# A change to a kernel

A Trainium2 kernel in Tile. Each change is traced through the code before it is run; then its result is given, and at the end why.

## The inputs

From the reference program:

~~~python
D_MODEL = 1024
BATCH = 1
SEQ = 512
DEPTH = 2
CHUNK = 64
N_META = 16
N_A_LAYERS = DEPTH // 2
N_B_LAYERS = DEPTH - N_A_LAYERS
D_RNN = 3 * D_MODEL // 2
N_LRU_BLOCKS = 16
LRU_BLOCK = D_RNN // N_LRU_BLOCKS
LRU_C = 8.0
CONV_A_WIDTH = 4
N_FOX_HEADS = 16
FOX_HEAD_DIM = D_MODEL // N_FOX_HEADS
Q_BLOCK = 128
D_FF = ((8 * D_MODEL // 3 + 255) // 256) * 256
CONV_F_WIDTH = 3
DN_ALPHA = (2 * DEPTH) ** 0.25
DN_BETA = (8 * DEPTH) ** -0.25
LN_EPS = 1e-5
kernel_name = "yoco_rglru_fox_convffn_deepnorm"
_drawn_inputs = setup_inputs
def setup_inputs(seed: int = 0) -> dict:
    key = jax.random.key(seed)
    ks = jax.random.split(key, 24)
    f32 = jnp.float32
    d = D_MODEL
    def nrm(k, shape, scale):
        return jax.random.normal(k, shape, f32) * scale
    u = jax.random.uniform(ks[9], (N_A_LAYERS, D_RNN), f32, 0.9, 0.999)
    a0 = u ** (1.0 / LRU_C)
    lam = jnp.log(a0) - jnp.log1p(-a0)
    kv_w = jnp.concatenate([
        nrm(ks[11], (d, d), d ** -0.5),
        nrm(ks[12], (d, d), d ** -0.5 * DN_BETA),
        nrm(ks[13], (d, N_FOX_HEADS), d ** -0.5),
    ], axis=1)
    return {
        "x": nrm(ks[0], (BATCH, SEQ, d), 1.0),
        "meta": nrm(ks[1], (N_META, d), 1.0),
        "a_w_in": nrm(ks[2], (N_A_LAYERS, d, 2 * D_RNN), d ** -0.5),
        "a_conv_w": nrm(ks[3], (N_A_LAYERS, CONV_A_WIDTH, D_RNN), CONV_A_WIDTH ** -0.5),
        "a_conv_b": nrm(ks[4], (N_A_LAYERS, D_RNN), 0.02),
        "a_w_r": nrm(ks[5], (N_A_LAYERS, N_LRU_BLOCKS, LRU_BLOCK, LRU_BLOCK), LRU_BLOCK ** -0.5),
        "a_b_r": nrm(ks[6], (N_A_LAYERS, D_RNN), 0.02),
        "a_w_i": nrm(ks[7], (N_A_LAYERS, N_LRU_BLOCKS, LRU_BLOCK, LRU_BLOCK), LRU_BLOCK ** -0.5),
        "a_b_i": nrm(ks[8], (N_A_LAYERS, D_RNN), 0.02),
        "a_lambda": lam,
        "a_w_out": nrm(ks[10], (N_A_LAYERS, D_RNN, d), D_RNN ** -0.5 * DN_BETA),
        "kv_w": kv_w,
        "kv_f_b": jax.random.uniform(ks[14], (N_FOX_HEADS,), f32, 1.0, 4.0),
        "b_w_in": nrm(ks[15], (N_B_LAYERS, d, 2 * d), d ** -0.5),
        "b_w_out": nrm(ks[16], (N_B_LAYERS, d, d), d ** -0.5 * DN_BETA),
        "f_w_in": nrm(ks[17], (DEPTH, d, 2 * D_FF), d ** -0.5),
        "f_conv_w": nrm(ks[18], (DEPTH, CONV_F_WIDTH, 2 * D_FF), CONV_F_WIDTH ** -0.5),
        "f_conv_b": nrm(ks[19], (DEPTH, 2 * D_FF), 0.02),
        "f_w_out": nrm(ks[20], (DEPTH, D_FF, d), D_FF ** -0.5 * DN_BETA),
        "ln1_g": 1.0 + nrm(ks[21], (DEPTH, d), 0.02),
        "ln1_b": nrm(ks[22], (DEPTH, d), 0.02),
        "ln2_g": 1.0 + nrm(ks[23], (DEPTH, d), 0.02),
        "ln2_b": nrm(jax.random.fold_in(key, 99), (DEPTH, d), 0.02),
    }
def setup_inputs(seed=0):
    import zlib
    import numpy as np
    out = dict(_drawn_inputs(seed))
    spreads = {}
    factors = {'a_b_r': 64.0,
     'a_b_i': 58.895,
     'kv_f_b': 166.704,
     'f_conv_b': 6.282,
     'kv_w': 3.006,
     'b_w_in': 4.486,
     'b_w_out': 3.584}
    for name, (base, spread) in spreads.items():
        noise = np.random.default_rng([zlib.crc32(name.encode()), seed]).standard_normal(out[name].shape)
        drawn = base * np.exp(spread * noise) if base else spread * noise
        out[name] = __import__('jax').numpy.asarray(drawn.astype(out[name].dtype))
    for name, factor in factors.items():
        out[name] = (out[name] * factor).astype(out[name].dtype)
    return out
~~~

## The kernel

This version passes the check below. Parts that the changes do not touch are left out, as marked.

~~~python
import math
from contextlib import ExitStack
import concourse.bass as bass
import concourse.tile as tile
from concourse import mybir
from concourse._compat import with_exitstack
F32 = mybir.dt.float32
F32R = mybir.dt.float32r
AF = mybir.ActivationFunctionType
ALU = mybir.AluOpType
AX = mybir.AxisListType
D, SEQ, META = 1024, 512, 16
T = SEQ + META
RNN, FF, HEADS, HD = 1536, 2816, 16, 64
KD, KR, KF = D // 128, RNN // 128, FF // 128
ALPHA = 4.0 ** 0.25
EPS = 1e-5
PAD = 4
SLOT = PAD + T
NG, NL = 45, 3
AHEAD, EARLY, URGENT = 50, 200, 200
BEFORE = "g0 g0 g1 g1"
SUMMED = "p1 p1"
STARTED = "p1 p1 v1"
PLAN = [
    "v1 v1 v1", "v1 p2 p2 p2", "p2 g2 g2", "p3 p3 p3 p3", "g3 g3 g4", "p4 p4 p4 p4", "v2 v2 v2 v2", "v2 g4 p5 p5",
    "p5 p5 g5 g5", "p6 p6 p6 p6", "v3 v3 v3 v3", "v3 p7 p7 p7", "p7 g6 g6 g7", "g7 e e e", "e e e e", "e e e"]
LRU_W = 960
LRU_AT = {"00": 0, "11": 128, "22": 256, "2": 384, "1": 416, "mid": 544, "12": 672, "10": 704, "mid lo": 832}
P_ACW, P_ACB, P_BR, P_BI, P_LAM = 0, 48, 60, 72, 84
P_FC = 96
P_LN = P_FC + 2 * 4 * 44
NPRM = P_LN + 2 * 4 * 8
class Slot:
    def __init__(self, ap):
        self.f, self.r = ap.bitcast(F32), ap.bitcast(F32R)
class Memory:
    def __init__(self, pool, n, name):
        self.pool, self.idle, self.count, self.name = pool, list(range(n)), 0, name
    def take(self, dtype):
        p = Place()
        p.owner, p.i = self, self.idle.pop(0)
        self.count += 1
        p.ap = self.pool.tile([128, 2 * SLOT], dtype, tag=f"{self.name}{p.i}", bufs=1, name=f"{self.name}_{self.count}")
        p.slots = [Slot(p.ap[:, :SLOT]), Slot(p.ap[:, SLOT:])]
        return p
class Place:
    def __getitem__(self, j):
        return self.slots[j]
    def free(self):
        self.owner.idle.append(self.i)
@with_exitstack
def trunk(ctx: ExitStack, tc: tile.TileContext, d, out):
    nc = tc.nc
    const = ctx.enter_context(tc.tile_pool(name="const", bufs=1))
    psum = ctx.enter_context(tc.tile_pool(name="psum", bufs=1, space=bass.MemoryType.PSUM))
    mem, loads = Memory(const, NG, "g"), Memory(const, NL, "l")
    turn, reserved = [0], set()
    def fresh_bank(i):
        return psum.tile([128, 512], F32, tag=f"b{i}", bufs=1, name="bank")
    def bank():
        while turn[0] % 8 in reserved:
            turn[0] += 1
        turn[0] += 1
        return fresh_bank((turn[0] - 1) % 8)
    prm = const.tile([128, NPRM], F32, name="prm")
    cst = const.tile([128, 272], F32, name="cst")
    small = const.tile([128, 176], F32, name="small")
    ones = const.tile([128, 128], F32, name="ones")
    fb = const.tile([128, HEADS], F32, name="fb")
    ident, tri = cst[:, 0:128], cst[:, 128:256]
    eps = small[:, 36:37]
    def col(i):
        return prm[:, i:i + 1]
    line, late = [None], [None]
    def kept(x, engine):
        if line[0]:
            tc.stamp_issue_order_token(x.ins, line[0] + engine)
        return x
    def tt(eng, o, a, b, op):
        return kept(eng.tensor_tensor(o, a, b, op=op), "v" if eng is nc.vector else "p")
    def stt(o, a, s, b, op0, op1):
        return kept(nc.vector.scalar_tensor_tensor(o, in0=a, scalar=s, in1=b, op0=op0, op1=op1), "v")
    def act(o, i, f, order=None, **k):
        x = nc.scalar.activation(o, i, f, **k)
        if order:
            tc.stamp_issue_order_token(x.ins, order)
            return x
        return kept(x, "a")
    def in_line(f):
        def run(*a, **k):
            line[0] = "norm"
            x = f(*a, **k)
            line[0] = None
            return x
        return run
    class Weights:
        def __init__(self, ap, per=8, width=128):
            self.ap, self.per, self.width = ap, per, width
            self.live = {}
        def get(self, i):
            n = i // self.per
            if n not in self.live:
                w = self.per * self.width
                raw, hi, lo = loads.take(F32), mem.take(F32R), mem.take(F32R)
                with tc.high_priority(EARLY):
                    nc.sync.dma_start(raw.ap[:, :w], self.ap[n])
                with tc.high_priority(AHEAD):
                    line[0] = late[0]
                    kept(nc.scalar.copy(hi.ap[:, :w], raw.ap[:, :w]), "a")
                    tt(nc.vector, lo.ap[:, :w], raw.ap[:, :w], hi.ap[:, :w].bitcast(F32), ALU.subtract)
                    line[0] = None
                raw.free()
# ... lines 114 to 117 left out
        def ahead(self, n):
            for i in range(n):
                self.get(i * self.per)
        def drop(self, upto):
            for n in sorted(self.live):
                if (n + 1) * self.per <= upto:
                    for p in self.live.pop(n):
                        p.free()
    def mm(ps, w, x, first, last):
        nc.tensor.matmul(ps, lhsT=w, rhs=x, start=first, stop=last)
    def turned(ps, x):
        nc.tensor.transpose(ps, x, ident[:x.shape[0], :x.shape[0]])
    def project(ps, W, base, xs, cols, n=None, k0=0, between={}):
        n = n or len(xs)
        for k, x in enumerate(xs, k0):
            if k in between:
                between[k]()
            wh, wl = W.get(base + k)
            xh, xl = x[0].r[:, cols], x[1].r[:, cols]
            mm(ps, wh, xh, k == 0, False)
            mm(ps, wh, xl, False, False)
            mm(ps, wl, xh, False, k == n - 1)
    def project_all(units, xs, between={}):
        n = len(xs)
        for k, x in enumerate(xs):
            if k in between:
                between[k]()
            for ps, W, base, cols in units:
                project(ps, W, base, [x], cols, n, k)
    def split(p, src, cols, rows=slice(0, 128), func=AF.Copy, **k):
        act(p[0].r[rows, cols], src, AF.Copy)
        tt(nc.vector, p[1].r[rows, cols], src, p[0].f[rows, cols], ALU.subtract)
    def split_half(p, src, cols):
        act(p[0].r[:, cols], src, AF.Copy, scale=0.5)
        stt(p[1].r[:, cols], src, 0.5, p[0].f[:, cols], ALU.mult, ALU.subtract)
    def tok(a, n):
        return slice(PAD + a, PAD + a + n)
    A = slice(PAD, SLOT)
    nc.vector.memset(ones, 1.0 / D)
    nc.vector.memset(eps, EPS)
    act(small[:, 37:38], eps, AF.Sigmoid)
    warm = fresh_bank(7)
    for _ in range(11):
        nc.tensor.matmul(warm[:, 0:128], lhsT=ones, rhs=ones, start=True, stop=True)
    xs, x32 = [], [mem.take(F32) for _ in range(KD // 2)]
    W_rec0, W_rec = Weights(d["w_rec0"], per=3), Weights(d["w_rec"])
    for k in range(KD):
        p = mem.take(F32R)
        for s in (p[0], p[1]):
            nc.gpsimd.memset(s.f[:, :PAD], 0.0)
        xs.append(p)
    for k in range(KD):
# ... lines 170 to 177 left out
    def log1p_series(o, e, t1, t2):
        nc.vector.tensor_scalar(t1, e, 2.0, None, op0=ALU.add)
        nc.vector.reciprocal(t2, t1)
        tt(nc.vector, t1, e, t2, ALU.mult)
        tt(nc.vector, t2, t1, t1, ALU.mult)
        nc.vector.tensor_scalar(o, t2, 1.0 / 15.0, None, op0=ALU.mult)
        for n in (13, 11, 9, 7, 5, 3):
            stt(o, o, 1.0 / n, t2, ALU.add, ALU.mult)
        stt(o, o, 1.0, t1, ALU.add, ALU.mult)
        nc.vector.tensor_scalar(o, o, 2.0, None, op0=ALU.mult)
    m8, p4 = small[:, 0:12], small[:, 12:24]
    def decay_rates():
        lam = prm[:, P_LAM:P_LAM + KR]
        w0, w1, w2, w3 = (small[:, 40 + 12 * i:52 + 12 * i] for i in range(4))
        act(w0, lam, AF.Abs)
        act(w0, w0, AF.Exp, scale=-1.0)
        log1p_series(w3, w0, w1, w2)
        nc.vector.tensor_scalar(w1, lam, -1.0, 0.0, op0=ALU.mult, op1=ALU.max)
        tt(nc.vector, w1, w1, w3, ALU.add)
        nc.vector.tensor_scalar(m8, w1, -8.0, None, op0=ALU.mult)
        nc.vector.tensor_scalar(p4, w1, 4.0, None, op0=ALU.mult)
        nc.sync.dma_start(cst, d["cst"])
        nc.sync.dma_start(fb, d["fb"])
    class Norm:
        def __init__(self, old, old32, halves, layer, which, tail, keep=True, last=False):
            self.old, self.old32, self.halves, self.tail, self.keep, self.last = old, old32, halves, tail, keep, last
            self.base = P_LN + (layer * 4 + which * 2) * 8
            self.rp, self.banks = None, {}
        def r(self, m, c):
            return self.rp[m // 2][m % 2].f[:, c]
        def add(self, m, h, ps, first, final):
            t0, n = self.halves[h]
            c = tok(t0, n)
            if self.rp is None:
                self.rp = self.old32 or [mem.take(F32) for _ in range(KD // 2)]
            r = self.r(m, c)
            early = KD - self.tail
            if final and m >= early:
                in_line(self.late)(m, h, c, ps[:, :n])
                return
            if first and self.old32:
                stt(r, self.old32[m // 2][m % 2].f[:, c], ALPHA, ps[:, :n], ALU.mult, ALU.add)
            elif first:
                hi, lo = self.old[m].slots
                stt(r, lo.f[:, c], ALPHA, ps[:, :n], ALU.mult, ALU.add)
                stt(r, hi.f[:, c], ALPHA, r, ALU.mult, ALU.add)
            else:
                tt(nc.vector, r, r, ps[:, :n], ALU.add)
            if not final:
                return
            if m == 0 and h == 0:
                self.S, self.Q, self.X = mem.take(F32), mem.take(F32), mem.take(F32)
            S, s = self.S[0].f[:, c], self.S[1].f[:, c]
            if m == 1:
                tt(nc.gpsimd, S, self.r(0, c), r, ALU.add)
            elif 1 < m < early:
                tt(nc.vector if m == early - 1 else nc.gpsimd, S, S, r, ALU.add)
        def sum(self, m, h, ps):
            t0, n = self.halves[h]
            r = self.r(m, tok(t0, n))
            tt(nc.vector, r, r, ps[:, :n], ALU.add)
        def late(self, m, h, c, ps):
            r, S = self.r(m, c), self.S[0].f[:, c]
            tt(nc.vector, r, r, ps, ALU.add)
            tt(nc.vector, S, S, r, ALU.add)
            self.square(m, h, c)
        @in_line
        def center(self, h, first):
            t0, n = self.halves[h]
            c = tok(t0, n)
            early = KD - self.tail
            S, s = self.S[0].f[:, c], self.S[1].f[:, c]
            mean = bank()[:, :n]
            mm(mean, ones, S, True, True)
            act(s, mean, AF.Copy, scale=KD / early)
            stt(S, s, -float(early), S, ALU.mult, ALU.add)
            for k in range(early):
                tt(nc.vector, self.r(k, c), self.r(k, c), s, ALU.subtract)
                self.square(k, h, c)
            for k in range(early, KD):
                r = self.r(k, c)
                if not first:
                    tt(nc.vector, r, r, s, ALU.subtract)
                elif self.old32:
                    stt(r, self.old32[k // 2][k % 2].f[:, c], ALPHA, s, ALU.mult, ALU.subtract)
                else:
                    hi, lo = self.old[k].slots
                    stt(r, lo.f[:, c], ALPHA, s, ALU.mult, ALU.subtract)
                    stt(r, hi.f[:, c], ALPHA, r, ALU.mult, ALU.add)
            act(small[:, 38:39], self.X[1].f[:, c.start:c.start + 1], AF.Sqrt)
        def square(self, m, h, c):
            r, q = self.r(m, c), self.Q[0].f[:, c]
            e = nc.vector if m >= KD - self.tail else nc.gpsimd
            if m == 0:
                act(q, r, AF.Square)
            else:
                x = (self.X[0], self.X[1], self.Q[1])[m % 3].f[:, c]
                act(x, r, AF.Square)
                tt(e, q, q, x, ALU.add)
        def its_bank(self, i, h):
            if self.last or h == 0:
                b = bank()
                self.banks[i] = (turn[0] - 1) % 8
                return b
            return fresh_bank(self.banks[i])
        def sums(self, h, parts, first, last):
            c = tok(*self.halves[h])
            if first:
                self.sum_banks = [self.its_bank(i, h)[:, :self.halves[h][1]] for i in range(2)]
            for ps, x in zip(self.sum_banks, parts):
                mm(ps, ones, x.f[:, c], first, last)
        @in_line
        def measure(self, h, parts=None):
            c = tok(*self.halves[h])
            self.sums(h, parts or (self.S[0], self.Q[0]), not parts, True)
            self.shift, q = self.sum_banks
            v, w = self.Q[0].f[:, c], self.X[0].f[:, c]
            act(w, self.shift, AF.Square)
            act(self.S[1].f[:, c], self.shift, AF.Copy)
            pass
            tt(nc.vector, v, q, w, ALU.subtract)
            act(v, v, AF.Sqrt, bias=eps)
        open = None
        def spread(self, h, new):
            chunk = in_line(self.chunk)
            yield in_line(self.begin)(h)
            for m in range(KD):
                yield chunk(h, m, new)
            yield in_line(self.lows)()
        def begin(self, h):
            v = self.Q[0].f[:, tok(*self.halves[h])]
            pass
            kept(nc.vector.reciprocal(v, v), "v")
            self.shifted(h, range(KD))
        def shifted(self, h, ms):
            t0, n = self.halves[h]
            c = tok(t0, n)
            for m in ms:
                r = self.r(m, c)
                if m < (4 if self.last else 3):
                    tt(nc.vector, r, r, self.shift, ALU.subtract)
                else:
                    tt(nc.gpsimd, r, r, self.S[1].f[:, c], ALU.subtract)
        def chunk(self, h, m, new):
            t0, n = self.halves[h]
            c = tok(t0, n)
            r = self.r(m, c)
            g, b = col(self.base + m), col(self.base + 8 + m)
            stt(r, r, g, self.Q[0].f[:, c], ALU.mult, ALU.mult)
            if self.last:
                act(r, r, AF.Identity, bias=b)
                o = slice(t0 - META, t0 - META + n)
                if h == 1 and m >= 6:
                    nc.sync.dma_start(out[m][:, o], r)
                elif m % 2:
                    pair = self.rp[m // 2].ap.rearrange("p (s x) -> p s x", s=2)
                    nc.sync.dma_start(out[m - 1:m + 1].rearrange("s p x -> p s x")[:, :, o], pair[:, :, c])
                return
            p = new[m]
            act(p[0].r[:, c], r, AF.Identity, bias=b)
            self.lows()
            self.open = p[1].r[:, c], r, b, p[0].f[:, c], ALU.add, ALU.subtract
        def lows(self):
            if self.open:
                stt(*self.open)
            self.open = None
        def residual(self):
            for h, (t0, n) in enumerate(self.halves):
                for m in range(KD):
                    r = self.r(m, tok(t0, n))
                    nc.gpsimd.tensor_scalar(r, r, 1.0, col(self.base + 8 + m), op0=ALU.mult, op1=ALU.add)
        def fresh(self):
            new = []
            for m in range(KD):
                p = mem.take(F32R)
                for s in p.slots:
                    nc.gpsimd.memset(s.f[:, :PAD], 0.0)
                new.append(p)
            return new
        def close(self):
            keep = self.keep
            if keep:
                self.residual()
            for p in ([] if keep else self.rp) + [self.S, self.Q, self.X]:
                p.free()
            return self.rp if keep else None
    def out_products(W, base, ins, norm, m, h, held={}, between={}, get=bank):
        K = len(ins)
        t0, n = norm.halves[h]
        if (m, h) in held:
            ps, k, b = held[m, h]
            reserved.remove(b)
        else:
            ps, k = get(), 0
        project(ps[:, :n], W, base + m * K, ins[k:], tok(t0, n), K, k, between)
        if h == 1:
            W.drop(base + (m + 1) * K)
        return ps
    def out_unit(W, base, ins, norm, m, h, first, final, held={}, between={}, get=bank):
        norm.add(m, h, out_products(W, base, ins, norm, m, h, held, between, get), first, final)
    def out_hold(W, base, ins, K, norm, m, h):
        t0, w = norm.halves[h]
        ps = bank()
        reserved.add((turn[0] - 1) % 8)
        project(ps[:, :w], W, base + m * K, ins, tok(t0, w), K)
        return ps, len(ins), (turn[0] - 1) % 8
    def out_last(W, base, ins, norm, first, following, held={}, tail=None):
        cut = KD - norm.tail
        for m in range(cut):
            for h in range(2):
                out_unit(W, base, ins, norm, m, h, first and not tail, True, held)
        for V, n in following:
            V.ahead(n)
        norm.center(0, first)
        W, base, ins = tail or (W, base, ins)
        K = len(ins)
        for m in range(cut, KD):
            with tc.high_priority(URGENT):
                out_unit(W, base, ins, norm, m, 0, first, True, held)
            if m == cut:
                norm.center(1, first)
        norm.new = new = norm.fresh()
        norm.steps = [norm.spread(i, new) for i in range(2)]
        def step(n):
            for _ in range(n):
                next(norm.steps[0])
        hooks = {cut: {K-1: lambda: norm.measure(0)}, cut + 1: {3: lambda: step(1), K - 1: lambda: step(2)}}
        for m in range(cut, KD):
            with tc.high_priority(URGENT):
                out_unit(W, base, ins, norm, m, 1, first, True, {}, hooks.get(m, {}))
                if m > cut and m < KD - 1:
                    step(1)
        for p in ins + (norm.old if first and not norm.old32 else []):
            p.free()
        return new
    def out_end(W, base, ins, norm, held):
        cut = KD - norm.tail
        norm.steps = [norm.spread(i, None) for i in range(2)]
        def step(n):
            for _ in range(n):
                next(norm.steps[0], None)
        for h in range(2):
            for m in range(KD):
                with tc.high_priority(URGENT):
                    between = {}
                    if h and m == KD - 1:
                        between[len(ins) - 1] = lambda: norm.sums(1, (norm.S[0], norm.Q[0]), True, False)
                    ps = out_products(W, base, ins, norm, m, h, held, between)
                    if m == cut:
                        norm.center(h, False)
                    if h and m == KD - 1:
                        in_line(norm.sum)(m, h, ps)
                    else:
                        norm.add(m, h, ps, False, True)
                    if h:
                        if m == 0:
# ... lines 434 to 437 left out
        with tc.high_priority(URGENT):
            t0, n = norm.halves[1]
            c = tok(t0, n)
            x = norm.X[(KD - 1) % 3] if (KD - 1) % 3 < 2 else norm.Q[1]
            in_line(act)(x.f[:, c], norm.r(KD - 1, c), AF.Square)
            norm.measure(1, (norm.rp[(KD - 1) // 2][(KD - 1) % 2], x))
            for _ in norm.steps[1]:
                pass
    def rest(norm):
        first, second = norm.steps
        def before(k):
            late[0] = 'norm'
            with tc.high_priority(URGENT):
                for _ in range(3 if k == 0 else 1):
                    next(first, None)
                if k == 1:
                    norm.measure(1)
                if k >= 5:
                    for _ in range(3 if k < KD - 1 else KD + 1):
                        next(second, None)
        return {k: lambda k=k: before(k) for k in range(KD)}
    HALVES = [(0, 272), (272, 256)]
    NEED = [(14, 258), (272, 256)]
    used = {}
    def gbank(first, n):
        used[first] = used.get(first, -1) + 1
        return fresh_bank(first + used[first] % n)
    W_lru, W_gate = Weights(d["w_lru"], per=1, width=LRU_W), Weights(d["w_gate"])
    xc, ax, stacks = [], [], {}
    def stack(g):
        x0, x1, x2 = xc[3 * g:3 * g + 3]
        p, e = mem.take(F32R), mem.take(F32R)
        first, second, ends = p[0], p[1], e[0]
        f0, f1, f2 = (ax[3 * g + i][1].f for i in range(3))
        stacks[g] = p, e
        def high(o, to, x, of):
            nc.gpsimd.tensor_scalar(o.r[to, A], x[of, A], 1.0, 0.0, op0=ALU.mult, op1=ALU.add)
        def low(o, to, p, x, of):
            tt(nc.vector, o.r[to, A], x[of, A], p[0].f[of, A], ALU.subtract)
        r = [slice(32 * i, 32 * i + 32) for i in range(4)]
        top, bottom = slice(0, 64), slice(64, 128)
# ... lines 479 to 486 left out
    def recurrent_in(g):
        first = {}
        if g == 0:
            for k in range(KD):
                for m in range(3):
                    for t0, n in HALVES:
                        if k == 0:
                            first[m, t0] = fresh_bank(len(first))
                        project(first[m, t0][:, :n + 4], W_rec0, 3 * k + m - k, xs[k:k + 1], slice(t0, t0 + n + 4), KD, k)
            W_rec0.drop(3 * KD)
        for m in range(3 * g, 3 * g + 3):
# ... lines 498 to 500 left out
            for t0, n in HALVES:
                if g == 0:
                    ps = first[m, t0]
                else:
                    ps = gbank(0, 4)
                    project(ps[:, :n + 4], W_rec, (m - 3) * KD, xs, slice(t0, t0 + n + 4))
                c = tok(t0, n)
                act(x.f[:, c], ps[:, 4:n + 4], AF.Identity, scale=col(P_ACW + 36 + m), bias=col(P_ACB + m))
                for j in (2, 1, 0):
                    stt(x.f[:, c], ps[:, j + 1:j + 1 + n], col(P_ACW + 12 * j + m), x.f[:, c], ALU.mult, ALU.add)
                split(p, x.f[:, c], c)
            W_rec.drop((m - 2) * KD)
            xc.append(p)
            ax.append(q)
    def lru(g):
        gates = []
        for mc in range(3):
            m = 3 * g + mc
            ri = mem.take(F32)
            for gate, bias in ((0, P_BR), (1, P_BI)):
                wh, wl = W_lru.get(2 * g + gate)
                p, e = stacks[g]
                x, x1 = xc[3 * g + mc], xc[3 * g + 1]
                parts = {0: [(wh, "1", p[0]), (wl, "10", x1[0])], 1: [(wh, "mid", e[0]), (wl, "mid lo", e[0])],
                         2: [(wh, "2", p[1]), (wl, "12", x1[0])]}[mc]
                parts = [(wh, str(11 * mc).zfill(2), x[0]), (wh, str(11 * mc).zfill(2), x[1]), (wl, str(11 * mc).zfill(2), x[0])] + parts
                for t0, n in HALVES:
                    ps = gbank(4, 4)
                    c = tok(t0, n)
                    for i, (w, name, y) in enumerate(parts):
                        o = LRU_AT[name]
                        mm(ps[:, :n], w[:, o:o + 128], y.r[:, c], i == 0, i == len(parts) - 1)
                    act(ri[gate].f[:, c], ps[:, :n], AF.Sigmoid, bias=col(bias + m), order="lru")
            gates.append(ri)
        W_lru.drop(2 * g + 2)
# ... lines 536 to 542 left out
        for mc in range(3):
            r = gates[mc][0].f[:, A]
            act(r, r, AF.Sqrt, order="lru")
        for mc in range(3):
            m = 3 * g + mc
            r, i = (s.f[:, A] for s in gates[mc].slots)
            a, x = (s.f[:, A] for s in ax[m].slots)
            stt(r, a, 1.0, r, ALU.add, ALU.mult)
            tt(nc.gpsimd, i, i, x, ALU.mult)
            tt(nc.vector, r, r, i, ALU.mult)
# ... lines 553 to 556 left out
    def gate_project(m):
        q = ax[m]
        for t0, n in HALVES:
            ps = gbank(0, 4)
            c = tok(t0, n)
            project(ps[:, :n], W_gate, m * KD, xs, c)
            if m < KR - 3:
                nc.vector.tensor_copy(q[0].f[:, c], ps[:, :n])
            else:
                act(q[0].f[:, c], ps[:, :n], AF.Gelu_apprx_tanh, order="lru")
        W_gate.drop((m + 1) * KD)
    def gate_finish(m):
        q, p = ax[m], mem.take(F32R)
        if m < KR - 3:
            act(q[0].f[:, A], q[0].f[:, A], AF.Gelu_apprx_tanh, order="lru")
        tt(nc.vector, q[1].f[:, A], q[0].f[:, A], q[1].f[:, A], ALU.mult)
        split(p, q[1].f[:, A], A)
        q.free()
        ps_in.append(p)
# ... lines 576 to 598 left out
    held = {(0, i): out_hold(W_aout, 0, ps_in[:-1], KR, norm, 0, i) for i in range(2)}
    h = out_last(W_aout, 0, ps_in, norm, True, [(W_fin[0], 4)], held)
    def conv_ffn(layer, before, halves, norm, following):
        h, h32 = before.new, before.rp
        norm.old32 = h32
        W, V = W_fin[layer], Weights(d[f"w_fout{layer}"])
        base = P_FC + layer * 4 * 44
        cols = slice(PAD + halves[0][0], PAD + halves[1][0] + halves[1][1])
        gs, ts = [], {}
        def conv(m, v, half, ps):
            t0, n = halves[half]
            i = base + 22 * v + m
            x = ts[m][v].f[:, tok(t0, n)]
            act(x, ps[:, 2:n + 2], AF.Identity, scale=col(i + 88), bias=col(i + 132))
            stt(x, ps[:, 1:n + 1], col(i + 44), x, ALU.mult, ALU.add)
            stt(x, ps[:, 0:n], col(i), x, ALU.mult, ALU.add)
            if half == 1:
                W.drop((2 * m + v + 1) * KD)
        def part(m, v, half):
            t0, n = halves[half]
            ps = bank()
            return ps[:, :n + 2], W, (2 * m + v) * KD, slice(PAD + t0 - 2, PAD + t0 + n)
        def first_chunks():
            mv = [(m, v) for m in range(2) for v in range(2)]
            for half in range(2):
                units = [part(m, v, half) for m, v in mv]
                project_all(units, h, {} if half else rest(before))
                if half == 0:
                    for m in range(2):
                        ts[m] = mem.take(F32)
                for (m, v), u in zip(mv, units):
                    conv(m, v, half, u[0])
            before.close()
        def gated(m):
            t = ts[m]
            a, b = t[0].f[:, cols], t[1].f[:, cols]
            act(a, a, AF.Gelu_apprx_tanh)
            tt(nc.vector, b, a, b, ALU.mult)
            p = mem.take(F32R)
            split(p, b, cols)
            t.free()
            gs.append(p)
# ... lines 641 to 644 left out
        for m in range(2, KF):
# ... lines 646 to 653 left out
            if m == half_way:
                for k in range(KD):
                    for half in range(2):
                        out_unit(V, 0, gs, norm, k, half, True, False)
                for p in gs:
                    p.free()
                gs = []
            gated(m)
        for p in h:
            p.free()
        if norm.last:
            held = {(i, 0): out_hold(V, KD * half_way, gs[:-1], half_way, norm, i, 0) for i in range(2)}
            return out_end(V, KD * half_way, gs, norm, held)
        held = {(0, i): out_hold(V, KD * half_way, gs[:-1], half_way, norm, 0, i) for i in range(2)}
# ... lines 668 to 670 left out
    after = Norm(None, None, HALVES, 0, 1, 2, keep=False)
    h = conv_ffn(0, norm, HALVES, after, [(W_v0, 4), (W_k, 1), (W_q, 1)])
    R = slice(0, HEADS)
# ... lines 674 to 681 left out
    def forget():
        act(e, z, AF.Abs)
        act(e, e, AF.Exp, scale=-1.0)
        log1p_series(lg, e, t1, t2)
        stt(z, z, 0.0, lg, ALU.min, ALU.subtract)
        hi, lo = lf.ap[:, 0:80], lf.ap[:, 80:160]
        act(hi, z, AF.Copy)
        tt(nc.vector, lo, z, hi.bitcast(F32), ALU.subtract)
    def forget_sums():
        for t0, n in HALVES:
            c = tok(t0, n)
            ps = gbank(6, 2)[:HEADS, :n]
            blocks = [(b, a, w) for b, (a, w) in enumerate(VT) if a < t0 + n]
            for b, a, w in blocks:
                x = max(a, t0)
                u = min(x - a, SEQ - (t0 + n - x))
                for j in range(2):
                    i = 80 * j + HEADS * b
                    mm(ps[:, x - t0:], lf.ap[:w, i:i + HEADS], upto[:w, u:u + t0 + n - x], b == j == 0, j == 1 and b == blocks[-1][0])
            C = [cs[0].r[32 * i:32 * i + HEADS, c] for i in range(4)]
            act(C[0], ps, AF.Copy)
            tt(nc.vector, C[1], ps, cs[0].f[R, c], ALU.subtract)
            act(C[2], ps, AF.Copy, scale=-1.0)
            tt(nc.vector, C[3], cs[0].f[R, c], ps, ALU.subtract)
        lf.free()
        zf.free()
    sg, sg0 = [], const.tile([128, 8, 2], F32, name="sg0")
    def gate_unit(m, half, ps=None):
        t0, n = NEED[half]
        if m % 2 == 0 and half == 0:
            sg.append(mem.take(F32))
        c = tok(t0, n)
        if ps is None:
            ps = gbank(0, 2)
# ... lines 716 to 718 left out
        if half == 0:
            nc.gpsimd.tensor_copy(sg0[:, m, :], o[:, tok(14, 2)])
        else:
            W_g.drop((m + 1) * KD)
    W_v = Weights(d["w_v"], per=4, width=256)
    VT = [(0, 16)] + [(16 + 128 * i, 128) for i in range(4)]
    V = {}
    def value_weights(quarter, k):
        return W_v.get((quarter - 1) * KD + k) if quarter else W_v0.get(k)
    def value_part(quarter, ti, ps, k):
        n = VT[ti][1]
        c = tok(*VT[ti])
        wh, wl = value_weights(quarter, k)
        if ti:
            xh, xl = h[k][0].r[:, c], h[k][1].r[:, c]
            mm(ps, xh, wh, k == 0, False)
            mm(ps, xl, wh, False, False)
            mm(ps, xh, wl, False, k == KD - 1)
            return
        if k:
            mm(ps[:n], xm[:, 48 * k:48 * k + n], wl, False, False)
        mm(ps, xm[:, 48 * k:48 * k + 48], wh, k == 0, k == KD - 1)
        if not k:
            mm(ps[:n], xm[:, 48 * k:48 * k + n], wl, False, False)
    def value_place(quarter, ti, ps):
        w = 256 if quarter else 256 + HEADS
        return ps[:VT[ti][1] if ti else 48, :w]
    def value_done(quarter, ti, ps):
# ... lines 747 to 752 left out
        if ti == 0:
# ... lines 754 to 756 left out
            x = room.ap[:META, :ps.shape[1]]
            act(x, ps[32:48], AF.Copy)
            tt(nc.vector, x, x, ps[:n], ALU.add)
            ps = x
            act(v[0].r[0:16, o], x[:, :256], AF.Copy)
            act(v[0].r[32:48, o], x[:, :256], AF.Copy)
            tt(nc.vector, v[0].r[64:80, o], x[:, :256], v[0].f[0:16, o], ALU.subtract)
        else:
            split(v, ps[:, :256], o)
# ... lines 766 to 774 left out
    def value_unit(quarter, ti):
        ps = value_place(quarter, ti, gbank(0, 2))
        for k in range(KD):
            value_part(quarter, ti, ps, k)
        value_done(quarter, ti, ps)
    nc.gpsimd.memset(xm.bitcast(F32), 0.0)
    QB, KB = [[mem.take(F32R) for _ in range(2)] for _ in range(2)]
    PM, MP = mem.take(F32R), mem.take(F32R)
    top, bottom = own = [slice(0, 64), slice(64, 128)]
    for p in QB + KB:
        for hp, s in enumerate(p.slots):
            if hp:
                nc.gpsimd.memset(s.f[top, :T], 0.0)
# ... lines 788 to 793 left out
    def pair_unit(j, which, half, ps=None):
# ... lines 795 to 798 left out
        t0, n = (NEED if which else HALVES)[half]
        W = W_q if which else W_k
        if ps is None:
            ps = gbank(0, 2)
            project(ps[:, :n], W, j * KD, h, tok(t0, n))
        c = slice(t0, t0 + n)
        a, lo = pairs[j][which], pairs[j][2][which]
        hi = a[1]
        act(hi.r[:, c], ps[:, :n], AF.Copy, scale=0.125 if which else 1.0)
        if which:
            stt(lo.r[:, c], ps[:, :n], 0.125, hi.f[:, c], ALU.mult, ALU.subtract)
        else:
            tt(nc.vector, lo.r[:, c], ps[:, :n], hi.f[:, c], ALU.subtract)
        if half == 0:
            return
# ... lines 814 to 823 left out
    def pair_start(j):
        bias_rows(j)
        pair_unit(j, 0, 0)
    def bias_rows(j):
        for hp in range(2):
            r, o = 2 * j + hp, 64 - 64 * hp
            nc.sync.dma_start(QB[j % 2][hp].f[o + 2:o + 4, :T], cs[0].f[r:r + 33:32, A])
            nc.sync.dma_start(KB[j % 2][hp].f[o:o + 2, :T], cs[0].f[64 + r:97 + r:32, A])
    m0 = const.tile([2, HEADS, META], F32, name="m0")
    st0 = const.tile([2, 3, HEADS], F32, name="st0")
    heads = {}
    def scores(i):
        j, hp = i // 2, i % 2
        ka, qa, kb, qb = pairs[j][0], pairs[j][1], KB[j % 2], QB[j % 2]
        XY = mem.take(F32)
        Z = heads[i - 1][2] if hp else mem.take(F32)
        X, Y, Z0 = XY[0], XY[1], Z[hp]
        P = [None, X.f[:, 0:144], X.f[:, 144:416], Y.f[:, 0:400], Z0.f[:, 0:528]]
        heads[i] = (P, XY, Z)
        bk = [gbank(2, 3) for _ in range(3)]
        place = {(4, 0): (bk[0], 0), (4, 1): (bk[1], 0), (3, 0): (bk[2], 0), (2, 0): (bk[0], 240), (1, 0): (bk[1], 288), (0, 0): (bk[2], 400)}
        st = small[:, 96 + 24 * hp:96 + 24 * hp + 24]
        for ti, (t0, n) in ((4, VT[4]), (3, VT[3]), (2, VT[2]), (1, VT[1]), (0, (14, 2))):
            nk = t0 + n
            parts = [(0, nk)] if nk <= 512 else [(0, 240), (240, 288)]
            q1, q2 = qa[hp].r[:, t0:t0 + n], qb[hp].r[rows[hp], t0:t0 + n]
            sc = []
            for x, (k0, kn) in enumerate(parts):
                pb, c0 = place[ti, x]
                ps = pb[:n, c0:c0 + kn]
                ks = slice(k0, k0 + kn)
                mm(ps, q1, ka[hp].r[:, ks], True, False)
                mm(ps, q2, kb[hp].r[rows[hp], ks], False, True)
                if ti and k0 + kn == nk:
                    dg = ps[:, kn - n:kn]
                    tt(nc.vector, dg, dg, tri[:n, :n], ALU.add)
                sc.append((ps, ks))
            if ti == 0:
                act(m0[:, i, :], sc[0][0], AF.Copy)
                break
            mx, sm, rc = st[:n, ti:ti + 1], st[:n, 8 + ti:9 + ti], st[:n, 16 + ti:17 + ti]
            mx2, sm2 = st[:n, 5:6], st[:n, 13:14]
            nc.vector.tensor_reduce(mx, sc[0][0], axis=AX.X, op=ALU.max, negate=True)
            if len(sc) > 1:
                nc.vector.tensor_reduce(mx2, sc[1][0], axis=AX.X, op=ALU.max, negate=True)
                tt(nc.vector, mx, mx, mx2, ALU.min)
            act(P[ti][:, sc[0][1]], sc[0][0], AF.Exp, bias=mx, accum_out=sm)
            if len(sc) > 1:
                act(P[ti][:, sc[1][1]], sc[1][0], AF.Exp, bias=mx, accum_out=sm2)
                tt(nc.vector, sm, sm, sm2, ALU.add)
            nc.vector.reciprocal(rc, sm)
            (nc.vector if ti < 2 else nc.gpsimd).tensor_scalar(P[ti], P[ti], rc, 0.0, op0=ALU.mult, op1=ALU.add)
            if ti > 2:
# ... lines 877 to 881 left out
    def weigh_early(i):
        P = heads[i][0]
# ... lines 884 to 895 left out
    def weigh_meta(i):
        P, pm = heads[i][0], PM[i % 2]
        bm = gbank(5, 3)
        for ti in range(1, 5):
            turned(bm[0:16, (ti - 1) * 128:ti * 128], P[ti][:, 0:16])
        act(pm.r[0:16, 0:512], bm[0:16, :], AF.Copy)
        act(pm.r[64:80, 0:512], bm[0:16, :], AF.Copy)
        tt(nc.vector, pm.r[32:48, 0:512], bm[0:16, :], pm.f[0:16, 0:512], ALU.subtract)
    def weigh_late(i):
        P, E3 = heads[i][0], heads[i][5][i % 2]
        b3 = gbank(5, 3)
        for ti in range(3, 5):
            turned(b3[:, (ti - 3) * 128:(ti - 2) * 128], P[ti][:, 272:400])
        act(E3.r[:, 0:256], b3[:, :256], AF.Copy)
        tt(nc.vector, E3.r[:, 256:512], b3[:, :256], E3.f[:, 0:256], ALU.subtract)
        heads[i][1].free()
        if i % 2:
            heads[i][2].free()
    og = []
    def mix(i):
# ... lines 916 to 921 left out
        for ti, ph, pl in ((1, E1[0].r[:, 0:512], E1[1].r[:, 0:512]), (2, E2[0].r[:, 0:384], E2[1].r[:, 0:384]),
                           (4, E2[0].r[:, 384:512], E2[1].r[:, 384:512]), (3, e3[:, 0:256], e3[:, 256:512])):
            vh, vl = (s.r[:, vc] for s in V[ti, ch].slots)
            ot = o[:, (ti - 1) * 128:]
            mm(ot[:, :ph.shape[1]], vh, ph, ti == 1, False)
            mm(ot[:, :ph.shape[1]], vh, pl, False, False)
            mm(ot[:, :ph.shape[1]], vl, ph, False, False)
        mm(o, V[0, ch][0].r[0:80, vc], PM[hp].r[0:80, 0:512], False, True)
        s_out = sg[j // 2][j % 2].f
        x = s_out[own[hp], PAD + META:]
        stt(x, x, 1.0, o[own[hp], :], ALU.add, ALU.mult)
        E1.free()
        E2.free()
        if hp:
            E3.free()
            p = mem.take(F32R)
            split_half(p, s_out[:, PAD + META:], slice(PAD + META, SLOT))
            og.append(p)
            if j % 2:
# ... lines 941 to 944 left out
    def meta_softmax(heads):
        n = len(heads)
        hb = [2, n, META]
        x = m0[:, heads[0]:heads[0] + n, :]
        a, b, c = (st0[:, i, heads[0]:heads[0] + n] for i in range(3))
        tt(nc.vector, x, x, cst[0:2, 256:272].unsqueeze(1).broadcast_to(hb), ALU.add)
        nc.vector.tensor_reduce(a, x, axis=AX.X, op=ALU.max)
        tt(nc.vector, x, x, a.unsqueeze(2).broadcast_to(hb), ALU.subtract)
        act(x, x, AF.Exp)
        nc.vector.tensor_reduce(b, x, axis=AX.X, op=ALU.add)
        nc.vector.reciprocal(c, b)
        tt(nc.vector, x, x, c.unsqueeze(2).broadcast_to(hb), ALU.mult)
    def meta_weigh(heads):
        ps = gbank(5, 3)
        for i in heads:
            turned(ps[0:16, 2 * i:2 * i + 2], m0[:, i, :])
        pm, c = MP[0], slice(2 * heads[0], 2 * heads[-1] + 2)
        act(pm.r[0:16, c], ps[0:16, c], AF.Copy)
        act(pm.r[64:80, c], ps[0:16, c], AF.Copy)
        tt(nc.vector, pm.r[32:48, c], ps[0:16, c], pm.f[0:16, c], ALU.subtract)
    def meta_mix(heads):
        ps = gbank(5, 3)
        for i in heads:
            j = i // 2
            mm(ps[:, 2 * i:2 * i + 2], V[0, j // 4][0].r[0:80, (j % 4) * 128:(j % 4) * 128 + 128], MP[0].r[0:80, 2 * i:2 * i + 2], True, True)
        js = slice(heads[0] // 2, heads[-1] // 2 + 1)
        for hp in range(2):
            o = ps[own[hp], 0:32].rearrange("p (j x q) -> p j x q", x=2, q=2)[:, js, hp, :]
            x = sg0[own[hp], js]
            stt(x, x, 1.0, o, ALU.add, ALU.mult)
    def meta_rows(j):
        split_half(og[j], sg0[:, j, :], tok(14, 2))
    W_bout, norm, held = [Weights(d[f"w_bout{i}"], per) for i, per in enumerate((6, 5, 8))], Norm(h, None, NEED, 1, 0, 3), {}
    def early_unit(m, half):
        out_unit(W_bout[0], 0, og[:6], norm, m, half, True, False, get=lambda: gbank(0, 2))
    def hold(m):
        held[m, 0] = out_hold(W_bout[2], -5 * KD, og[:6], KD, norm, m, 0)
    def unit(f, *a):
        return lambda: f(*a)
# ... lines 984 to 988 left out
    def run(names):
        for name in names:
            tasks[name].pop(0)()
    for half in range(2):
        tiles = ((1, 2), (3, 4))[half]
# ... lines 994 to 997 left out
        for k in range(KD):
            if k in between:
                between[k]()
            for ti, ps in zip(tiles, vs):
                value_part(0, ti, ps, k)
            project(k_ps[:, :kn], W_k, 0, [h[k]], tok(kt, kn), KD, k)
            project(q_ps[:, :qn], W_q, 0, [h[k]], tok(qt, qn), KD, k)
        for ti, ps in zip(tiles, vs):
            value_done(0, ti, ps)
        pair_unit(0, 0, half, k_ps)
# ... lines 1008 to 1012 left out
    for k in range(KD):
        for i in range(2):
            nc.gpsimd.tensor_scalar(xm[:, 48 * k + 32 * i:48 * k + 32 * i + META], h[k][i].f[:, tok(0, META)], 1.0, 0.0, op0=ALU.mult, op1=ALU.add)
    value_unit(0, 0)
    W_k.get(KD)
# ... lines 1018 to 1027 left out
    for _ in step:
        pass
    batches = range(0, 12), range(12, 16)
    for i in range(HEADS):
        now = PLAN[i].split()
        step = scores(i + 1) if i < HEADS - 1 else iter(range(3))
        now = [[]] * (4 - len(now)) + [[x] for x in now]
        batch = batches[i == HEADS - 1] if i in (11, HEADS - 1) else None
        if i == 12:
# ... lines 1037 to 1061 left out
    for p in [cs, PM, MP, V[0, 0], V[0, 1]] + QB + KB:
        p.free()
    out_last(W_bout[1], 0, og[6:], norm, True, [(W_fin[1], 4)], held, (W_bout[2], -5 * KD, og))
    LAST = [(16, 256), (272, 256)]
    conv_ffn(1, norm, LAST, Norm(None, None, LAST, 1, 1, 2, keep=False, last=True), [])
def _tiles(w, order=None):
    k, m = w.shape
    return w.reshape(k // 128, 128, m // 128, 128).transpose(2, 0, 1, 3)
def _pack(t, per=8):
    n, p, c = t.shape
    return t.reshape(n // per, per, p, c).transpose(0, 2, 1, 3).reshape(n // per, p, per * c)
def _cols(v):
    return v.reshape(-1, 128).T
def _layout(i):
# ... lines 1076 to 1085 left out
    for g in range(4):
        for t, name in enumerate(("a_w_r", "a_w_i")):
            full = np.zeros((384, 384), np.float32)
            for b in range(4):
                full[96 * b:96 * b + 96, 96 * b:96 * b + 96] = i[name][0, 4 * g + b]
            t = lru[g, t]
            for c in range(3):
                t[:, 128 * c:128 * c + 128] = full[128 * c:128 * c + 128, 128 * c:128 * c + 128]
            last, begin = full[128:192, 96:128], full[192:256, 256:288]
            t[0:64, 384:416] = t[64:128, 384:416] = t[64:128, 672:704] = begin
            t[0:64, 512:544] = t[64:128, 512:544] = t[0:64, 800:832] = last
            t[0:32, 544:672] = t[32:64, 544:672] = t[0:32, 832:960] = full[256:288, 128:256]
            t[64:96, 544:672] = t[96:128, 544:672] = t[96:128, 832:960] = full[96:128, 128:256]
# ... lines 1099 to 1124 left out
    a["prm"] = np.concatenate(cols, axis=1)
    a["fb"] = np.broadcast_to(i["kv_f_b"], (128, HEADS))
    a["upto"] = np.triu(np.ones((128, SEQ), np.float32))
    tri = np.where(np.arange(128)[None, :] <= np.arange(128)[:, None], 0.0, -1e30)
    tri0 = np.where(np.arange(META)[None, :] <= np.arange(128)[:, None] + META - 2, 0.0, -1e30)
    a["cst"] = np.concatenate([np.eye(128), tri, tri0], axis=1).astype(np.float32)
    return {k: np.ascontiguousarray(v) for k, v in a.items()}
def kernel(**inputs):
# ... lines 1133 to 1137 left out
    aps = {k: nc.dram_tensor(k + "_d", v.shape, mybir.dt.from_np(v.dtype), kind="ExternalInput").ap() for k, v in arrays.items()}
    out = nc.dram_tensor("out_d", (KD, 128, SEQ), F32, kind="ExternalOutput").ap()
# ... lines 1140 to 1146 left out
~~~

## The check

Each version is built for the chip and then run in the instruction-level simulator with its race detector on. The run must end, and the outputs must be finite and agree with the reference within bounds. A version can fail by a data race, a semaphore race, a deadlock, NaN or inf, wrong values, a read of memory that it has not written, or a refusal by the build. The simulator fills memory that was never written with NaN and refuses most reads of bytes that still belong to an earlier tile. Tile gives a tile its slot at its first write; tiles of one tag take their slots in the order in which the code first writes them, while other ready work may be reordered; a deadlock over slots is found when the kernel is built. The race detector takes semaphore waits and drains, with what follows from them, as order. Queue order serves between TensorE's matmuls and transposes, except in the row-tile case below; on another engine it does not order a compute instruction's write after an earlier compute instruction's read, whatever the distance. It also counts as data races, when nothing orders them, two engines on one PSUM bank and 32-partition quadrant, reads included; two matmuls from different row tiles of one tiling mode into one bank and quadrant; and two Pool instructions in which different Q7 cores both read or both write the same 16 partitions, the cores being counted from each operand's start partition. A wait on an engine's compute instruction covers its earlier compute instructions. Most reads of SBUF or PSUM bytes last written under another tensor's name are refused, padding included.

## Change 1, to the kernel above

~~~diff
--- before.py
+++ after.py
@@ -274,6 +274,11 @@
                 x = (self.X[0], self.X[1], self.Q[1])[m % 3].f[:, c]
                 act(x, r, AF.Square)
                 tt(e, q, q, x, ALU.add)
+        def places(self, h):
+            n = self.halves[h][1]
+            blocks = -(-n // 128)
+            w = -(-n // blocks // 32) * 32
+            return w, [min(i * w, n - w) for i in range(blocks)]
         def its_bank(self, i, h):
             if self.last or h == 0:
                 b = bank()
@@ -281,22 +286,29 @@
                 return b
             return fresh_bank(self.banks[i])
         def sums(self, h, parts, first, last):
-            c = tok(*self.halves[h])
+            t0, n = self.halves[h]
+            w, at = self.places(h)
             if first:
-                self.sum_banks = [self.its_bank(i, h)[:, :self.halves[h][1]] for i in range(2)]
-            for ps, x in zip(self.sum_banks, parts):
-                mm(ps, ones, x.f[:, c], first, last)
+                self.shift = self.its_bank(0, h)
+                self.stat = self.its_bank(2, h) if not last else self.shift[:, 496:]
+            mm(self.shift[:, :n], ones, parts[0].f[:, tok(t0, n)], first, last)
+            for q, x in enumerate(parts):
+                for i, o in enumerate(at):
+                    mm(self.stat[:w, 4 * q + i:4 * q + i + 1], x.f[:, PAD + t0 + o:PAD + t0 + o + w], ones[:, 0:1], first and (last or q == i == 0), last and (first or q == 1 and i == len(at) - 1))
         @in_line
         def measure(self, h, parts=None):
-            c = tok(*self.halves[h])
+            t0, n = self.halves[h]
+            w, at = self.places(h)
+            B = len(at)
             self.sums(h, parts or (self.S[0], self.Q[0]), not parts, True)
-            self.shift, q = self.sum_banks
-            v, w = self.Q[0].f[:, c], self.X[0].f[:, c]
-            act(w, self.shift, AF.Square)
-            act(self.S[1].f[:, c], self.shift, AF.Copy)
-            pass
-            tt(nc.vector, v, q, w, ALU.subtract)
-            act(v, v, AF.Sqrt, bias=eps)
+            few = small[:, 144 + 16 * h:160 + 16 * h]
+            sh, v = few[:w, 0:B], few[:w, 4:4 + B]
+            kept(nc.vector.tensor_copy(sh, self.stat[:w, 0:B]), "v")
+            act(self.S[1].f[:, tok(t0, n)], self.shift[:, :n], AF.Copy)
+            tt(nc.vector, v, sh, sh, ALU.mult)
+            tt(nc.vector, v, self.stat[:w, 4:4 + B], v, ALU.subtract)
+            act(v, v, AF.Sqrt, bias=eps[:w])
+            self.v = v
         open = None
         def spread(self, h, new):
             chunk = in_line(self.chunk)
@@ -305,17 +317,24 @@
                 yield chunk(h, m, new)
             yield in_line(self.lows)()
         def begin(self, h):
-            v = self.Q[0].f[:, tok(*self.halves[h])]
-            pass
-            kept(nc.vector.reciprocal(v, v), "v")
-            self.shifted(h, range(KD))
+            t0, n = self.halves[h]
+            w, at = self.places(h)
+            early = ((0,) if self.last else ())
+            self.shifted(h, early)
+            kept(nc.vector.reciprocal(self.v, self.v), "v")
+            self.rstd = self.its_bank(1, h)
+            for i, a in enumerate(at):
+                mm(self.rstd[:, a:a + w], self.v[:, i:i + 1].broadcast_to([w, 128]), ident[:w, :w], True, True)
+            self.shifted(h, [m for m in range(KD) if m not in early])
+            if not self.last:
+                act(self.Q[0].f[:, tok(t0, n)], self.rstd[:, :n], AF.Copy)
         def shifted(self, h, ms):
             t0, n = self.halves[h]
             c = tok(t0, n)
             for m in ms:
                 r = self.r(m, c)
                 if m < (4 if self.last else 3):
-                    tt(nc.vector, r, r, self.shift, ALU.subtract)
+                    tt(nc.vector, r, r, self.shift[:, :n], ALU.subtract)
                 else:
                     tt(nc.gpsimd, r, r, self.S[1].f[:, c], ALU.subtract)
         def chunk(self, h, m, new):
@@ -323,7 +342,7 @@
             c = tok(t0, n)
             r = self.r(m, c)
             g, b = col(self.base + m), col(self.base + 8 + m)
-            stt(r, r, g, self.Q[0].f[:, c], ALU.mult, ALU.mult)
+            stt(r, r, g, self.rstd[:, :n] if m < 2 or self.last else self.Q[0].f[:, c], ALU.mult, ALU.mult)
             if self.last:
                 act(r, r, AF.Identity, bias=b)
                 o = slice(t0 - META, t0 - META + n)
~~~

### Trace

1. Diff inventory.
 - `places(h)`: block width `w` and offsets `at`, from the half's `n`.
 - `sums`: `shift` in bank index 0. `stat` is columns 496: of the same bank, or its own bank when `last` is False. Stationary and moving roles are swapped for the statistics, at `stat[:w, 4q+i]`.
 - `measure`: statistics go to `small[:, 144+16h:160+16h]`; Square into X[0] is gone; the root runs on `[w, B]`.
 - `begin`: reciprocal on `self.v`, bank index 1 becomes `rstd`, broadcast matmuls with `ident`, and a copy to Q[0] unless last.
 - `shifted`: slices `shift[:, :n]`.
 - `chunk`: reads `rstd` for m<2 or last, else Q[0].

2. `places`. For n=272: blocks=3, `-272//3`=-91, `//32`=-3, so w=96 and at=[0,96,176]; 176+96=272. For n=258: blocks 3, -86 gives -3, w=96, at=[0,96,162]. For n=256: blocks 2, w=128, at=[0,128]. Every block stays inside the half. Blocks overlap only in the third, at 176..191 or 162..191.

3. `sums` with first=last=True. `shift[:, :n]` fills at most columns 0..271. The statistics land at 496+{0,1,2,4,5,6}, inside 512. Does a later start=True destroy `shift`? `first and (last or ...)` makes each statistic matmul its own group. The Trainium skill's PSUM page says such a flag clears bits over bank and quadrants, not data, and nothing accumulates onto `shift` afterwards. The means survive.

4. `sums` split, only in `out_end`, h=1, n=256. The first call has start on q=i=0 only, with M=128, clearing all four quadrants; columns 1, 4 and 5 then find clear bits and overwrite. The second call has start False everywhere and adds. `shift` sits in another bank (`its_bank(0)` against `its_bank(2)`, both `bank()`), so neither start clears the other. `stop` falls on q=1, i=1. The sums cover S plus r7 and Q plus r7², as before.

5. Operand orientation. `lhsT=x.f[:, ... w]` is K=128, M=w; `rhs=ones[:, 0:1]` is 1/D, N=1. The output row p is the mean of token t0+o+p. Both operands are F32, and the columns read lie inside `tok(t0,n)`, which `add`, `center` and `square` wrote.

6. `measure`. `small` has 176 columns; h=1 uses 160..175, and the `scores` scratch ends at 96+24+24=144. `sh` is columns 0..B-1 and `v` 4..4+B-1 with B at most 3, so they are disjoint. `tt(v, stat, v)` has one PSUM input. `eps[:w]` matches the partitions. Rows past w are neither written nor read. Are ACT's copy of `shift` and the DVE copy of `stat` a collision in one bank? Both go through one tile, and Tile serializes same-bank pairs of two engines.

7. `begin`. `self.v[:, i:i+1].broadcast_to([w,128])` is stationary [w,128]; moving is `ident[:w,:w]`. out[m,j]=sum_k v[k]·I[k,j]=v[j] on all 128 partitions. Row tiles start at partition 0. `ident` is `cst`, loaded in `decay_rates`, whose call is not printed, but the passing transposes use it. Is a zero-step stationary operand legal? An operand is a start address with step/count pairs; dim 0 steps one row, and the zero step is in the free dimension. The encoding described holds it. Each of the B matmuls is start/stop; the overlapping 16 or 30 columns are rewritten with the same token's value from the other block. All n columns are filled: 96+96+80 new for n=272.

8. State overwritten early? In `out_last`, `measure(0)` is the hook at m=cut, `begin(0)` at m=cut+1, k=3, and chunks 0 and 1 at K-1. `measure(1)` comes at `rest` k=1, so `self.v` and `self.shift` of h=0 are spent. `begin(1)` comes at k=5, after the `rstd` readers m=0,1 and the Q[0] copy. Chunks m≥2 read Q[0] at their own half's columns, written by that copy.

9. Bank rotation, non-last, tail 2. Let m=6, h=1 take x. Then shift0=x+1, m=7 takes x+2, rstd0=x+3, and the four `first_chunks` units take x+4..x+7. h=1 reuses x+1 and x+3, neither under an open unit. The second half of units takes x..x+3 only after `before(7)`, which exhausts both generators. Tail 3: x, x+1, x+2, x+3, x+4, then units x+5..x+8; 8 wraps to x, again free of x+1 and x+3. Two `bank()` calls per such norm remain, so `turn` is unchanged downstream. For `after`, the consuming banks of values, keys and queries are in unprinted lines; if they come from `bank()` the same count holds.

10. Bank rotation, last norm. h=0 takes shift0 and rstd0. In h=1, with m=7 on bank y: center(1)=y-1, m=6 is y-2, m=5 y-3, m=4 y-4, m=3 y-5, m=2 y-6. If `begin(0)` runs after m=1, rstd0=y-7, which is y+1, the bank of shift1. This needs all eight chunks of h=0 emitted before the m=7 hook, since the last norm reads `rstd` in every chunk. The step counts are in the left-out lines of `out_end`. Two steps per m from 1 finish ten yields at m=5, which is safe; one per m would not be. `next(..., None)` shows that exhaustion is expected. The printed lines do not decide it. rstd1=y+3 reuses m=3's ps bank (y-5), whose reader is already emitted.

11. `in_line` tokens: `measure` and `begin` stamp vector and ACT work in code order. Each consumer's matmul producer is emitted earlier: stat before the copy, reciprocal before the rstd matmul, rstd before the Q[0] copy. In last, `shifted` m=0 before the reciprocal needs, of these matmul results, only `shift`. No cycle appears.

12. Removed lines: Square to X[0] fed only the old variance; no other reader relied on it. Q[0] is overwritten by ACT after the stat matmuls read it, and Tile tracks that reuse. `center`'s Sqrt on X[1] is unaffected.

13. Weighing. No certain fault was found. The riskiest new access is `chunk` reading `self.rstd` from PSUM for all m in the last norm, which turns on the unseen step counts; the zero-step stationary operand comes next. For the other norms the `m < 2` test and the Q[0] copy close the lifetime. The forecast is a pass, with a slot deadlock as the main residue.

Verdict before the run: it passes the check (chance of passing: 82 in 100).

### Result

The version passed the check.

## Why change 1 passed

A near version deadlocked:

~~~text
DeadlockException: Deadlock detected!
Tile l_168_12429 (needed by I-12432, InstDMACopy from kernel.py::107) is waiting for a slot of tag 'l2' of pool 'const' (bufs=1); all of that tag's slots are held by l_165_12237.
Tile l_169_12497 (needed by I-12500, InstDMACopy from kernel.py::107) is waiting for a slot of tag 'l0' of pool 'const' (bufs=1); all of that tag's slots are held by l_166_12299.
Tile bank_11946 (needed by I-11948, InstMatmult from kernel.py::127) is waiting for a slot of tag 'b4' of pool 'psum' (bufs=1); all of that tag's slots are held by bank_11921.
[cut]
~~~

From that version to this one:

~~~diff
--- before.py
+++ after.py
@@ -290,9 +290,10 @@
             w, at = self.places(h)
             if first:
-                self.shift, self.stat = (self.its_bank(i, h) for i in (0, 2))
+                self.shift = self.its_bank(0, h)
+                self.stat = self.its_bank(2, h) if not last else self.shift[:, 496:]
             mm(self.shift[:, :n], ones, parts[0].f[:, tok(t0, n)], first, last)
             for q, x in enumerate(parts):
                 for i, o in enumerate(at):
-                    mm(self.stat[:w, 4 * q + i:4 * q + i + 1], x.f[:, PAD + t0 + o:PAD + t0 + o + w], ones[:, 0:1], first and q == i == 0, last)
+                    mm(self.stat[:w, 4 * q + i:4 * q + i + 1], x.f[:, PAD + t0 + o:PAD + t0 + o + w], ones[:, 0:1], first and (last or q == i == 0), last and (first or q == 1 and i == len(at) - 1))
         @in_line
         def measure(self, h, parts=None):
~~~

The weak place is PSUM bank rotation where a closing norm overlaps `first_chunks`. For h=1, `its_bank` reuses h=0's bank through `fresh_bank(self.banks[i])`, even if an open unit holds it.

Tail 3, near version, with x the bank of m=5, h=1: shift x+1, stat x+2, m=6 x+3, rstd x+4, m=7 x+5. The four units take x+6, x+7, x and x+1. `norm.measure(1)`, called at k=1, then asks for x+1. The fourth unit holds it until its conversion, emitted after all k; its later products need lines that come behind that measurement.

The message fits: `bank_11946` waits for b4, held by `bank_11921`. Between them lie 12 matmuls of k=0 and four chunks of three instructions, 24 in all, if every instruction takes one id. I-11948 follows two tile names, as in the near line that takes shift and stat together. That this is the tail-3 norm is likely; the message names no norm.

Here `self.stat = self.its_bank(2, h) if not last else self.shift[:, 496:]` drops one bank. The units take x+5, x+6, x+7 and x, leaving x+1 and x+3 free. Columns 496 to 502 lie beyond the 272 of shift. The rule comes from the code's slots and the build message.

The trace in hindsight. Step 9 decided it: "8 wraps to x, again free of x+1 and x+3" holds on recount, and one more bank would move the fourth unit onto x+1. Step 13 names the last norm's `rstd` reads as riskiest, though the near version's run points to the rotation that step 9 had closed. Step 10 rested on step counts left out of `out_end`, step 7 on the unprinted call of `decay_rates`, and step 9 partly on the unprinted bank uses after the `after` norm. The pass settles these for the build and simulator, the zero-step stationary operand of step 7 included; it says nothing of the chip.

To carry over. When a change adds a PSUM tile to a rotation whose later half reuses recorded banks, count the banks modulo 8 up to the consumer's open accumulations, for each tail length, and check that no reused bank is held by one of them.
